# A change to a kernel

A Trainium2 kernel in Tile. Each change is traced through the code before it is run; then its result is given, and at the end why.

## The inputs

From the reference program:

~~~python
D_MODEL = 1024
BATCH = 1
SEQ = 2048
DEPTH = 1
N_MIXERS = 3
N_RWKV = (DEPTH + 2) // N_MIXERS
N_RET = (DEPTH + 1) // N_MIXERS
N_MOBA = DEPTH // N_MIXERS
RWKV_HEAD = 64
RWKV_HEADS = D_MODEL // RWKV_HEAD
RWKV_DECAY_LORA = 64
RWKV_AAA_LORA = 64
RWKV_GATE_LORA = 160
RWKV_GN_EPS = 64e-5
RET_HEADS = 4
RET_QK_DIM = D_MODEL // RET_HEADS
RET_V_DIM = 2 * D_MODEL // RET_HEADS
RET_CHUNK = 128
RET_ROPE_BASE = 10000.0
RET_GN_EPS = 1e-5
MOBA_HEADS = 16
MOBA_HEAD_DIM = D_MODEL // MOBA_HEADS
MOBA_BLOCK = 256
MOBA_TOPK = 3
MOBA_Q_CHUNK = 16
FFN_DIM = 2816
CONV_WIDTH = 3
LN_EPS = 1e-5
DEEPNORM_ALPHA = (2 * DEPTH) ** 0.25
DEEPNORM_BETA = (8 * DEPTH) ** -0.25
kernel_name = 'hybrid_rwkv7_retnet_moba_convffn'
~~~

The reference program's inputs, by name, type and shape:

~~~text
x: float32 [1, 2048, 1024]
rwkv_mix: float32 [1, 6, 1024]
rwkv_w_rkv: float32 [1, 3, 1024, 1024]
rwkv_w0: float32 [1, 1024]
rwkv_w1: float32 [1, 1024, 64]
rwkv_w2: float32 [1, 64, 1024]
rwkv_a0: float32 [1, 1024]
rwkv_a1: float32 [1, 1024, 64]
rwkv_a2: float32 [1, 64, 1024]
rwkv_g1: float32 [1, 1024, 160]
rwkv_g2: float32 [1, 160, 1024]
rwkv_k_k: float32 [1, 1024]
rwkv_k_a: float32 [1, 1024]
rwkv_r_k: float32 [1, 16, 64]
rwkv_gn_g: float32 [1, 1024]
rwkv_gn_b: float32 [1, 1024]
rwkv_w_o: float32 [1, 1024, 1024]
ret_w_in: float32 [0, 1024, 6144]
ret_gn_g: float32 [0, 2048]
ret_gn_b: float32 [0, 2048]
ret_w_o: float32 [0, 2048, 1024]
moba_w_qkv: float32 [0, 1024, 3072]
moba_w_o: float32 [0, 1024, 1024]
ffn_w_in: float32 [1, 1024, 5632]
ffn_conv_w: float32 [1, 3, 5632]
ffn_conv_b: float32 [1, 5632]
ffn_w_out: float32 [1, 2816, 1024]
ln1_g: float32 [1, 1024]
ln1_b: float32 [1, 1024]
ln2_g: float32 [1, 1024]
ln2_b: float32 [1, 1024]
~~~

## The kernel

This version passes the check below. Parts that the changes do not touch are left out, as marked.

~~~python
import heapq
import math
from collections import deque
from contextlib import ExitStack
import numpy as np
import concourse.bass as bass
import concourse.tile as tile
from concourse import mybir
F32 = mybir.dt.float32
F32R = mybir.dt.float32r
I32 = mybir.dt.int32
AF = mybir.ActivationFunctionType
OP = mybir.AluOpType
PSUM = bass.MemoryType.PSUM
DRAM = bass.MemoryType.DRAM
T, D, FF = 2048, 1024, 2816
NT = T // 128
KD = D // 128
# ... lines 19 to 27 left out
class Plan:
    def __init__(self, slots, fifo=False):
        self.free = dict(slots)
        self.fifo = fifo
        self.nodes = []
    def add(self, eng, dur, prio, fn, deps=(), take=(), give=(), lat=None):
        n = Node()
        n.eng, n.dur, n.prio, n.fn = eng, dur, prio, fn
        n.lat = {"PE": 0.2, "ACT": 0.25, "DVE": 0.13, "SP": 2.3}[eng] if lat is None else lat
        n.take, n.give = take, give
        n.deps = [d for d in deps if d is not None]
        n.outs, n.left, n.start = [], len(n.deps), None
        for d in n.deps:
            d.outs.append(n)
        self.nodes.append(n)
        return n
# ... lines 44 to 73 left out
                        out.append(n)
                        cnt += 1
                        heapq.heappush(ev, (now + n.dur, cnt, "e", n))
                        cnt += 1
                        heapq.heappush(ev, (now + n.dur + n.lat, cnt, "d", n))
                        break
                    skipped.append(x)
                for x in skipped:
                    heapq.heappush(q, x)
            if not ev:
                raise RuntimeError(f"no group can start: {self.free}")
            now = ev[0][0]
            while ev and ev[0][0] <= now + 1e-9:
                _, _, kind, n = heapq.heappop(ev)
                if kind == "d":
                    for s in n.give:
                        self.free[s] += 1
                    for m in n.outs:
                        m.left -= 1
                        if not m.left:
                            heapq.heappush(ready.setdefault(m.eng, []), (m.prio, idx[id(m)], m))
        self.span = now
        return out
class K:
    def __init__(self, tc, a, dbg=None):
        self.tc, self.nc, self.a, self.dbg = tc, tc.nc, a, dbg
        self.plan_only = False
    def ld(self, out, in_):
        return self.nc.sync.dma_start(out, in_)
    st = ld
    def mv(self, out, in_):
        return self.nc.gpsimd.dma_start(out, in_)
    def split(self, H, L, x):
        self.nc.scalar.activation(H, x, AF.Copy)
        self.nc.vector.tensor_tensor(L, x, H, op=OP.subtract)
    def mm3(self, ps, lH, lL, rH, rL, start, stop):
        nc = self.nc
        nc.tensor.matmul(ps, lH, rH, start=start, stop=False)
        nc.tensor.matmul(ps, lH, rL, start=False, stop=False)
# ... lines 113 to 123 stand in the diff
            nc.vector.scalar_tensor_tensor(out if i == 2 else y, w, 1.5, y, op0=OP.add, op1=OP.mult)
    def run(self, phases="ASWF", scratch=None):
        tc, nc, a = self.tc, self.nc, self.a
        with ExitStack() as ctx:
            dram = ctx.enter_context(tc.tile_pool(name="dram", bufs=1, space=DRAM))
            self.S = {}
            mk = scratch or (lambda shape, name: dram.tile(shape, F32, name=name))
            for t in range(NT):
                for q in ("vc", "vg", "gnbg", "Y"):
                    self.S[q, t] = mk([128, D], f"{q}_{t}")
                self.S["gs", t] = mk([128, 2, D], f"gs_{t}")
                for h in range(2):
                    s = mk([129, 5, 512], f"in_{t}_{h}")
                    self.S["in", t, h] = s[1:129]
                    for i, q in enumerate(("r", "kp", "kkn", "b", "th")):
                        self.S[q, t, h] = s[0:128, i] if q == "kkn" else s[1:129, i]
                    self.S["kk0", t, h] = s[128:129, 2]
                    c = slice(h * 512, h * 512 + 512)
                    for q in ("vc", "vg", "gnbg", "Y"):
                        self.S[q, t, h] = self.S[q, t][:, c]
                    self.S["gateg", t, h] = self.S["gs", t][:, 0, c]
                    self.S["svbg", t, h] = self.S["gs", t][:, 1, c]
            self.x1T = [dram.tile([128, KD, 512], F32, name=f"x1T_{b}") for b in range(T // 512)]
            self.xn1 = [dram.tile([128, D], F32, name=f"xn1_{t}") for t in range(NT)]
            self.NU = [dram.tile([64, 1024], F32, name=f"NU_{t}") for t in range(NT)]
            self.XD = [dram.tile([64, 1024], F32, name=f"XD_{t}") for t in range(NT)]
            top = ctx.enter_context(tc.tile_pool(name="top", bufs=1))
            self.ident = top.tile([128, 128], F32, name="ident")
            self.ld(self.ident, a["c_ident"])
            if "A" in phases:
                self.phase_a()
            if "S" in phases:
                self.phase_s()
            if "W" in phases:
# ... lines 158 to 165 stand in the diff
            E = lambda **kw: ctx.enter_context(tc.tile_pool(**kw))
            o = self.TA
            sl = o["slots"]
            cst = E(name="a_cst", bufs=1)
            wp = E(name="a_w", bufs=1)
            xp = E(name="a_x", bufs=sl["xT"])
            xh = E(name="a_xh", bufs=sl["xh"])
            wk = E(name="a_wk", bufs=2)
            sm = E(name="a_sm", bufs=2)
            pg = E(name="a_pg", bufs=sl["pg"], space=PSUM)
            ph = E(name="a_ph", bufs=sl["ph"], space=PSUM)
            plp = E(name="a_pl", bufs=sl["pl"], space=PSUM)
            TT = nc.vector.tensor_tensor
            STT = nc.vector.scalar_tensor_tensor
            CP = lambda out, in_, **kw: nc.scalar.activation(out, in_, AF.Copy, **kw)
            v8 = lambda ap: ap.rearrange("p (h i) -> p h i", i=64)
            bc8 = lambda ap: ap.unsqueeze(2).to_broadcast([128, 8, 64])
            ctx.enter_context(tc.manual_schedule())
            W = lambda tag: wk.tile([128, 512], F32, name=tag, tag=tag, bufs=sl[tag])
            pl = self.plan_a = Plan({**sl, **{f"W{h}{k}": 1 for h in range(2) for k in range(KD)}}, fifo=True)
            mb = lambda n: n * 4 / 2 ** 20
            def dma(prio, n, fn, deps=(), **kw):
                return pl.add("SP", max(0.5, 2.6 * mb(n)), prio, fn, deps, lat=2.2, **kw)
            mix = cst.tile([128, 6, KD], F32, name="mix")
            mix1 = cst.tile([128, 6, KD], F32, name="mix1")
            hid2s = [cst.tile([128, 256], F32R, name=f"hid2_{i}") for i in range(2)]
            junk = cst.tile([128, 64], F32, name="junk")
            def f_mix():
                self.ld(mix, a["mixT"])
            def f_init():
                nc.vector.tensor_scalar(mix1, mix, -1.0, 1.0, op0=OP.mult, op1=OP.add)
            def f_ones():
                ones = wk.tile([128, 256], F32, name="ones", tag="z", bufs=1)
                nc.vector.memset(ones, 1.0)
                for h2 in hid2s:
                    nc.vector.tensor_copy(h2[64:128], ones[64:128])
            n_mix = pl.add("DVE", 0.1, -100, f_init, [dma(-100, 6 * KD * 128, f_mix)])
            n_ones = pl.add("DVE", 0.7, -40, f_ones)
            C = {}
            prev = {}
            for sw, (q, wi, mm, ml) in enumerate((("k", 1, 2, 4), ("v", 2, 3, 5), ("r", 0, 0, 1))):
                base = sw * NT // 2 * o["g"]
                wt = base + o["wt"]
                M1 = 224 if q == "v" else 128
                l1 = a[{"k": "a1d", "v": "g1d", "r": "w1d"}[q]]
                def staged(prio, n, src, shape, tag="stg", **kw):
# ... lines 212 to 215 left out
                    return ref, dma(prio, n, fn, take=("stg",) + kw.get("take", ()))
                def two(prio, ref, n_ld, d, fH, fL, deps=()):
                    n1 = pl.add("ACT", 0.52 * d, prio, fH, [n_ld] + list(deps))
                    return pl.add("DVE", 0.6 * d, prio, fL, [n1], give=("stg",))
                l1n = []
                for k2 in range(KD // 2):
                    ref, n = staged(wt + 0.1 * k2 - 10, 256 * M1, l1[:, 2 * k2:2 * k2 + 2], [128, 2, M1],
                                    take=("l1",) if k2 == 0 else ())
                    def fH(ref=ref, k2=k2, sw=sw, M1=M1):
                        if k2 == 0:
                            for x in "HL":
                                C["l1" + x, sw] = cst.tile([128, KD, 224], F32R, name=f"l1{x}", tag=f"l1{x}")
                        CP(C["l1H", sw][:, 2 * k2:2 * k2 + 2, 0:M1], ref["t"])
# ... lines 229 to 231 left out
                    l1n.append(two(wt + 0.1 * k2 - 10, ref, n, M1 / 256, fH, fL, l1n[-1:]))
                wn = {}
                def weights(h):
                    for k in range(KD):
                        pr = wt + 0.1 * k + 10 * h
                        ref, n = staged(pr, 128 * 512, a["w_rkv"][wi, k * 128:(k + 1) * 128, h * 512:(h + 1) * 512],
                                        [128, 512], take=(f"W{h}{k}",))
                        def fH(ref=ref, h=h, k=k, sw=sw):
                            for x in "HL":
                                C[x, h, k, sw] = wp.tile([128, 512], F32R, name=f"W{x}{h}{k}")
                            CP(C["H", h, k, sw], ref["t"])
# ... lines 243 to 247 left out
                for h in range(2):
                    c = slice(h * 512, h * 512 + 512)
                    pr = wt + 5 + 10 * h
                    def alloc2(sw=sw):
                        C["l2", sw] = [cst.tile([128, D], F32R, name=f"l2{x}", tag=f"l2{x}") for x in "ABC"]
                    if q == "v":
                        ref, n = staged(pr, 128 * 512, a["g2"][0:128, c], [128, 512], take=() if h else ("l2",))
                        def fH(ref=ref, h=h, c=c, sw=sw, alloc2=alloc2):
                            if h == 0:
                                alloc2()
                            CP(C["l2", sw][0][:, c], ref["t"])
                        def fL(ref=ref, c=c, sw=sw):
                            TT(C["l2", sw][1][:, c], ref["t"], C["l2", sw][0][:, c], op=OP.subtract)
                        l2n.append(two(pr, ref, n, 1, fH, fL, l2n[-1:]))
                        ref, n = staged(pr + 0.1, 96 * 512, a["g2r"][:, c], [96, 512])
                        def fH(ref=ref, c=c, sw=sw):
                            CP(C["l2", sw][2][0:96, c], ref["t"])
                        def fL(ref=ref, c=c, sw=sw):
                            g = C["l2", sw][2]
                            TT(g[64:96, c], ref["t"][64:96], g[64:96, c], op=OP.subtract)
                        l2n.append(two(pr + 0.1, ref, n, 1, fH, fL, l2n[-1:]))
                    else:
                        nm = "a2" if q == "k" else "w2"
                        ref, n = staged(pr, 128 * 512, a[nm + "d"][:, c], [128, 512], take=() if h else ("l2",))
                        def fA(ref=ref, h=h, c=c, sw=sw, alloc2=alloc2):
                            if h == 0:
                                alloc2()
                            CP(C["l2", sw][0][:, c], ref["t"])
                        nA = pl.add("ACT", 0.52, pr, fA, [n] + l2n[-1:], give=("stg",))
                        ref, n = staged(pr + 0.1, 128 * 512, a[nm + "s"][:, c], [128, 512])
                        def fz(ref=ref):
                            ref["z"] = wk.tile([128, 512], F32R, name="l2z", tag="z", bufs=1)
                            CP(ref["z"], ref["t"])
                        def fB(ref=ref, c=c, sw=sw):
                            TT(C["l2", sw][1][:, c], ref["t"], ref["z"], op=OP.subtract)
                        def fb(ref=ref, c=c, sw=sw):
                            CP(C["l2", sw][1][64:65, c], ref["t"][64:65])
                        n1 = pl.add("ACT", 0.52, pr + 0.1, fz, [n, nA, n_ones], take=("z",))
                        n2 = pl.add("DVE", 0.6, pr + 0.1, fB, [n1], give=("z",))
                        l2n.append(pl.add("ACT", 0.4, pr + 0.1, fb, [n2], give=("stg",)))
                weights(1)
                rows = {"k": ("k_k", "k_a"), "v": ("gn_g", "gn_b"), "r": ("r_k",)}[q]
                def f_rows(sw=sw, rows=rows):
                    for i, nm in enumerate(rows):
                        C[nm] = cst.tile([128, D], F32, name=f"row_{nm}", tag=f"row{i}")
                        self.ld(C[nm], bc_rows(a[nm]))
                n_row = dma(wt + 8, 2 * 128 * D, f_rows, take=("row",))
                users = []
                G = T // 256
                for g in range(G):
                    gb = base + g * o["g"]
                    last = g == G - 1
                    X = {}
                    def f_x(X=X, g=g):
                        X["xT"] = xT = xp.tile([128, KD, 257], F32, name="xT")
                        if g == 0:
                            nc.gpsimd.memset(xT[:, :, 0:1], 0.0)
                            self.ld(xT[:, :, 1:257], a["xT"][:, :, 0:256])
                        else:
                            self.ld(xT, a["xT"][:, :, g * 256 - 1:g * 256 + 256])
                    n_x = dma(gb + o["ml"] + o["ldp"], 128 * KD * 257, f_x, take=("xT",))
                    def prep(tag, mi, pr, fin=(), X=X, n_x=n_x):
                        out = []
                        for u in range(4):
                            def f_t(u=u):
                                x = X[tag, u] = xp.tile([128, 2, 256], F32, name="xi", bufs=sl["xi"])
                                for j in range(2):
                                    k = u * 2 + j
                                    CP(x[:, j], X["xT"][:, k, 1:257], scale=mix1[:, mi, k:k + 1])
                            def f_xi(u=u):
                                x = X[tag, u]
                                for j in range(2):
                                    k = u * 2 + j
                                    STT(x[:, j], X["xT"][:, k, 0:256], mix[:, mi, k:k + 1], x[:, j],
                                        op0=OP.mult, op1=OP.add)
                            def f_H(u=u):
                                H = xh.tile([128, 2, 256], F32R, name="xiH")
                                L = xh.tile([128, 2, 256], F32R, name="xiL")
                                X[tag + "s", u] = (H, L)
                                CP(H, X[tag, u])
                            def f_L(u=u):
                                H, L = X[tag + "s", u]
                                TT(L, X[tag, u], H, op=OP.subtract)
                            p = pr + 0.2 * u
                            n1 = pl.add("ACT", 0.64, p, f_t, [n_x, n_mix] + out[-1:] * (u > 2), take=("xi",))
                            n2 = pl.add("DVE", 0.72, p, f_xi, [n1], give=fin if u == 3 else ())
                            n3 = pl.add("ACT", 0.52, p, f_H, [n2], take=("xh",))
                            out.append(pl.add("DVE", 0.6, p, f_L, [n3], give=("xi",)))
                        return out
                    pn = prep("l", ml, gb + o["ml"])
                    def f_l1(X=X, sw=sw, q=q):
                        hp = X["hp"] = ph.tile([128, 256], F32, name="hp")
                        lH, lL = C["l1H", sw], C["l1L", sw]
                        for k in range(KD):
                            H, L = X["ls", k // 2]
                            self.mm3(hp, lH[:, k, 0:128], lL[:, k, 0:128], H[:, k % 2], L[:, k % 2], k == 0, k == KD - 1)
                        if q == "v":
                            hr = X["hr"] = ph.tile([128, 256], F32, name="hr")
                            for k in range(KD):
                                H, L = X["ls", k // 2]
                                self.mm3(hr[0:96], lH[:, k, 128:224], lL[:, k, 128:224], H[:, k % 2], L[:, k % 2],
                                         k == 0, k == KD - 1)
                    lp = gb + o["l1"]
                    n_l1 = pl.add("PE", 5.2 if q == "v" else 2.6, lp, f_l1, pn + l1n, take=("ph",),
# ... lines 352 to 360 stand in the diff
                            CP(X["gH"], X["sg"])
                            CP(X["gR"], X["sr"])
                        def f_gl(X=X):
                            TT(X["gL"], X["sg"], X["gH"], op=OP.subtract)
                            TT(X["gR"][32:64], X["sr"][32:64], X["gR"][32:64], op=OP.subtract)
                        n_h = pl.add("ACT", 1.2, lp, f_sg, [n_l1], take=("hid",), give=("ph",))
                        n_hid = [pl.add("DVE", 0.65, lp, f_gl, [n_h])]
                    else:
# ... lines 369 to 375 stand in the diff
                            CP(X["hid"], hs)
                            X["h2"] = hid2s[g % 2]
                            CP(X["h2"][0:64], hs[0:64])
                        def f_hl(X=X):
                            TT(X["hid"][64:128], X["hs"][64:128], X["hid"][64:128], op=OP.subtract)
                        n_h = pl.add("ACT", 0.9, lp, f_hid, [n_l1, n_ones], take=("hid",), give=("ph",) if q == "r" else ())
                        n_hid = [n_h, pl.add("DVE", 0.35, lp, f_hl, [n_h], give=("ph",) if q == "k" else ())]
                    pn = prep("m", mm, gb + o["mm"], ("xT",))
                    for h in range(2):
                        c = slice(h * 512, h * 512 + 512)
                        hn, st = [], {}
                        for tl in range(2):
                            t = g * 2 + tl
                            ts = slice(tl * 128, tl * 128 + 128)
                            pr = gb + 5.6 * (2 * h + tl)
                            po = pr + 5.6 + o["post"]
                            Z = {}
                            rows_end = bool(last and h and tl)
                            def f_mm(X=X, Z=Z, ts=ts, sw=sw, h=h):
                                ps = Z["ps"] = pg.tile([128, 512], F32, name="ps")
                                for k in range(KD):
                                    H, L = X["ms", k // 2]
                                    self.mm3(ps, H[:, k % 2, ts], L[:, k % 2, ts], C["H", h, k, sw], C["L", h, k, sw],
                                             k == 0, k == KD - 1)
                            n_mm = pl.add("PE", 5.14, pr, f_mm, pn + [wn[h, k] for k in range(KD)], take=("pg",),
                                          give=(("xh",) * 4 if h and tl else ()) +
                                          (tuple(f"W{h}{k}" for k in range(KD)) if last and tl else ()))
                            def f_l2(X=X, Z=Z, ts=ts, sw=sw, c=c, q=q):
                                p2 = Z["p2"] = plp.tile([128, 512], F32, name="p2")
                                w = C["l2", sw]
                                if q == "v":
                                    nc.tensor.matmul(p2, X["gH"][:, ts], w[0][:, c], start=True, stop=False)
                                    nc.tensor.matmul(p2, X["gL"][:, ts], w[0][:, c], start=False, stop=False)
                                    nc.tensor.matmul(p2, X["gH"][:, ts], w[1][:, c], start=False, stop=False)
                                    nc.tensor.matmul(p2, X["gR"][:, ts], w[2][0:96, c], start=False, stop=True)
                                else:
                                    nc.tensor.matmul(p2, X["hid"][:, ts], w[0][:, c], start=True, stop=False)
                                    nc.tensor.matmul(p2, X["h2"][:, ts], w[1][:, c], start=False, stop=True)
                            n_l2 = pl.add("PE", 0.86 if q == "v" else 0.43, pr + 0.1, f_l2, n_hid + l2n, take=("pl",),
                                          give=(("hid",) if h and tl else ()) + (("l2",) if last and h and tl else ()))
                            def store(nm, src, deps, give, prio, t=t, h=h, extra=None):
                                def fn():
                                    s = src()
                                    self.st(self.S[nm, t, h], s)
                                    if extra:
                                        self.st(self.S[extra, t, h], s[0:1])
                                return dma(prio, 128 * 512, fn, deps, give=give)
                            if q == "k":
                                def f_av(Z=Z):
                                    Z["av"] = W("av")
                                    nc.scalar.activation(Z["av"], Z["p2"], AF.Sigmoid)
                                def f_w(Z=Z, c=c):
                                    Z["w"] = W("w")
                                    STT(Z["w"], Z["av"], -1.0, C["k_a"][:, c], op0=OP.add, op1=OP.mult)
                                def f_kp(Z=Z):
                                    Z["kp"] = W("kp")
                                    STT(Z["kp"], Z["w"], 1.0, Z["ps"], op0=OP.add, op1=OP.mult)
                                def f_kr(Z=Z, c=c):
                                    Z["kr"] = W("kr")
                                    TT(Z["kr"], Z["ps"], C["k_k"][:, c], op=OP.mult)
                                def f_ss(Z=Z, st=st, tl=tl):
                                    if tl == 0:
                                        st["ss"] = sm.tile([128, 2, 8], F32, name="ss")
                                    for i in range(8):
                                        nc.scalar.activation(junk, Z["kr"][:, 64 * i:64 * i + 64], AF.Square,
                                                             accum_out=st["ss"][:, tl, i:i + 1])
                                n_av = pl.add("ACT", 0.48, po, f_av, [n_l2], take=("av",), give=("pl",))
                                n_w = pl.add("DVE", 0.6, po, f_w, [n_av, n_row], take=("w",))
                                n_kr = pl.add("DVE", 0.6, po, f_kr, [n_mm, n_row], take=("kr",))
                                n_kp = pl.add("DVE", 0.6, po, f_kp, [n_w, n_mm, n_kr] + users * rows_end, take=("kp",),
                                              give=("w", "pg") + ("row",) * rows_end)
                                users += [n_kp] * last
                                store("kp", lambda Z=Z: Z["kp"], [n_kp], ("kp",), po + 1)
                                hn.append(pl.add("ACT", 1.95, po + 0.5, f_ss, [n_kr] + hn))
                                st[tl] = (Z, n_av, t, po, n_w, store)
                            elif q == "v":
                                def f_v(Z=Z):
                                    Z["v"] = W("av")
# ... lines 454 to 462 stand in the diff
                                    TT(v8(Z["vc"]), v8(Z["v"]), bc8(Z["mu"]), op=OP.subtract)
                                def f_vg(Z=Z):
                                    Z["vg"] = W("w")
                                    TT(Z["vg"], Z["v"], Z["p2"], op=OP.mult)
                                def f_gg(Z=Z, c=c):
                                    Z["gg"] = W("kp")
                                    TT(Z["gg"], Z["p2"], C["gn_g"][:, c], op=OP.mult)
                                def f_gb(Z=Z, c=c):
                                    Z["gb"] = W("kr")
                                    TT(Z["gb"], Z["p2"], C["gn_b"][:, c], op=OP.mult)
                                n_v = pl.add("ACT", 1.95, po, f_v, [n_mm], take=("av",), give=("pg",))
                                n_gg = pl.add("DVE", 0.6, po, f_gg, [n_l2, n_row], take=("kp",))
                                n_gb = pl.add("DVE", 0.6, po, f_gb, [n_l2, n_row, n_gg] + users * rows_end, take=("kr",),
                                              give=("row",) * rows_end)
                                users += [n_gb] * last
                                n_vg = pl.add("DVE", 0.6, po, f_vg, [n_v, n_gb], take=("w",), give=("pl",))
                                n_vc = pl.add("DVE", 0.8, po, f_vc, [n_v, n_vg], take=("kr",), give=("av",))
                                store("gateg", lambda Z=Z: Z["gg"], [n_gg], ("kp",), po + 1)
                                store("gnbg", lambda Z=Z: Z["gb"], [n_gb], ("kr",), po + 1)
                                store("vg", lambda Z=Z: Z["vg"], [n_vg], ("w",), po + 1)
                                store("vc", lambda Z=Z: Z["vc"], [n_vc], ("kr",), po + 1)
                            else:
                                def f_in(Z=Z, t=t, h=h):
                                    Z["kp"], Z["vg"], Z["gb"] = W("av"), W("kr"), W("av")
                                    self.ld(Z["kp"], self.S["kp", t, h])
                                    self.ld(Z["vg"], self.S["vg", t, h])
                                    self.ld(Z["gb"], self.S["gnbg", t, h])
                                def f_th(Z=Z):
                                    Z["th"] = W("w")
                                    nc.scalar.activation(Z["th"], Z["p2"], AF.Tanh, scale=0.5)
                                def f_r(Z=Z):
                                    Z["r"] = W("kp")
                                    CP(Z["r"], Z["ps"])
                                def f_w1(Z=Z, c=c):
                                    Z["sb"] = sm.tile([128, 8], F32, name="mu")
                                    TT(Z["kp"], Z["kp"], C["r_k"][:, c], op=OP.mult)
# ... lines 499 to 505 stand in the diff
                                    TT(Z["vg"], Z["vg"], Z["gb"], op=OP.add)
                                n_in = pl.add("SP", 1.9, pr - 6, f_in, take=("av", "kr", "av"), lat=2.3)
                                n_th = pl.add("ACT", 0.48, po, f_th, [n_l2], take=("w",), give=("pl",))
# ... lines 509 to 515 stand in the diff
                                store("r", lambda Z=Z: Z["r"], [n_r], ("kp",), po + 1)
                                store("svbg", lambda Z=Z: Z["vg"], [n_o2], ("kr",), po + 1)
                        if q == "k":
                            def f_rn(st=st):
                                s2 = st["ss"].rearrange("p a b -> p (a b)")
                                nc.vector.tensor_scalar(s2, s2, 1e-24, None, op0=OP.max)
                                st["rn"] = sm.tile([128, 2, 8], F32, name="rn")
                                self.rsqrt(sm, st["rn"].rearrange("p a b -> p (a b)"), s2, 16)
                            n_rn = pl.add("DVE", 1.55, st[1][3] + 1, f_rn, hn)
                            for tl in range(2):
                                Z, n_av, t, po, n_w, store = st[tl]
                                def f_kn(Z=Z, st=st, tl=tl):
                                    TT(v8(Z["kr"]), v8(Z["kr"]), bc8(st["rn"][:, tl]), op=OP.mult)
                                def f_bb(Z=Z):
                                    TT(Z["av"], Z["kr"], Z["av"], op=OP.mult)
                                n_kn = pl.add("DVE", 0.6, po + 2, f_kn, [n_rn])
                                n_bb = pl.add("DVE", 0.6, po + 2.1, f_bb, [n_kn, n_av, n_w])
                                s1 = store("kkn", lambda Z=Z: Z["kr"], [n_bb], ("kr",), po + 3, extra="kk0")
                                store("b", lambda Z=Z: Z["av"], [n_bb], ("av",), po + 3)
            if self.plan_only:
                return pl.order()
            for n in pl.order():
                n.fn()
    TS = dict(T=24.4, lds=-4.3, hs=4.7, inv=24.6, mrg=70.2, uv=0.0, st=54.9, cs=18.0,
              slots=dict(lds=2, pw=4, P=2, Pi=2, Pe=2, AR=3, BKn=3, Gm=3, PC=3, BKT=2, NUs=2, XU=2, XT=2, X11=1, mp=1,
                         FT=1, UV=2, pc=3, Yt=2))
    def phase_s(self):
        tc, nc, a = self.tc, self.nc, self.a
        with ExitStack() as ctx:
            E = lambda **kw: ctx.enter_context(tc.tile_pool(**kw))
            cst = E(name="s_cst", bufs=1)
            ldp = E(name="s_ld", bufs=2)
            wk = E(name="s_wk", bufs=2)
            ch3 = E(name="s_ch3", bufs=3)
            ch2 = E(name="s_ch2", bufs=2)
            sm = E(name="s_sm", bufs=2)
            pw = E(name="s_pw", bufs=4, space=PSUM)
            pm = E(name="s_pm", bufs=1, space=PSUM)
            pc = E(name="s_pc", bufs=3, space=PSUM)
            TT = nc.vector.tensor_tensor
            CP = lambda out, in_, **kw: nc.scalar.activation(out, in_, AF.Copy, **kw)
            MM = lambda out, l, r, **kw: nc.tensor.matmul(out, l, r, **{**dict(start=True, stop=True), **kw},
# ... lines 558 to 582 left out
            st = {"S0": sm.tile([128, 8, 64], F32, name="state")}
            nc.vector.memset(st["S0"], 0.0)
            V = {}
            o = self.TS
            pl = self.plan = Plan(o["slots"])
# ... lines 588 to 591 left out
            for t in range(NT):
                v = V[t] = {}
                b = t * o["T"]
                P = lambda off, b=b: b + off
                grams, pcs, ars = [], [], {}
                for h in range(2):
                    hb = b + h * o["hs"]
                    first = ("AR", "BKn", "Gm", "PC") if h == 0 else ()
                    def f_load(t=t, h=h):
                        l = tile_of(t, f"l{h}", ldp, [128, 5, 512], tag="lds")
                        self.ld(l, self.S["in", t, h])
                    n_l = pl.add("SP", 0.5, hb + o["lds"], f_load, take=("lds",), lat=5.2)
                    def f_cs(t=t, h=h, tri=None, nm=None):
                        ps = tile_of(t, (nm, h), pw, [128, 512], tag="pw")
                        MM(ps, tri, V[t][f"l{h}"][:, 4])
# ... lines 607 to 616 left out
                    def f_alloc(t=t):
# ... lines 618 to 620 left out
                        tile_of(t, "PC", sm, [128, 8, 2], bufs=3)
# ... lines 622 to 629 left out
                    n_M = pl.add("DVE", 0.6, hb + 0.5, f_M, [n_Pe], take=first, give=("Pe",))
                    if h == 0:
                        n_alloc = n_M
                    n_R = pl.add("DVE", 0.6, hb + 0.6, f_R, [n_P])
# ... lines 634 to 638 left out
                    def f_pc(t=t, h=h):
                        CP(V[t]["PC"][:, 4 * h:4 * h + 4], V[t]["pcp", h])
# ... lines 641 to 643 left out
                    for i, n_x in ((0, n_M), (1, n_R)):
                        def f_tr(t=t, h=h, i=i):
                            l = V[t][f"l{h}"]
                            ps = tile_of(t, ("tr", h, i), pw, [128, 4, 2, 64], tag="pw")
                            for p in range(4):
                                nc.tensor.transpose(ps[:, p].rearrange("q c t -> q (c t)"),
                                                    l[:, 2 - 2 * i, p * 128:(p + 1) * 128], self.ident)
                        def f_ar(t=t, h=h, i=i):
                            ps, AR = V[t]["tr", h, i], V[t]["AR"][:, :, 4 * h:4 * h + 4, i]
                            if i:
                                CP(AR.rearrange("q c p t -> q p c t"), ps)
                            else:
                                f = ps.rearrange("q p c t -> q p (c t)")
                                CP(AR[:, 0, :, 1:64], f[:, :, 0:63], scale=-1.0)
                                CP(AR[:, 1], f[:, :, 63:127], scale=-1.0)
                                CP(AR[:, 0, :, 0:1], f[:, :, 127:128], scale=-1.0)
# ... lines 660 to 664 left out
                    for c in range(2):
                        for part in range(2):
# ... lines 667 to 674 left out
                            n_bks.append(pl.add("DVE", 0.67, hb + 1.1 + c, f_bk, [n_Pi, n_alloc, n_R, n_M] +
                                                (n_bks + trs if last else []), give=("Pi", "lds") if last else ()))
                        def f_tb(t=t, h=h, c=c):
                            ps = tile_of(t, ("tb", h, c), pw, [128, 4, 128], tag="pw")
                            for p in range(4):
                                hd = 8 * h + 2 * p
                                nc.tensor.transpose(ps[:, p], V[t]["BKn"][:, c, hd:hd + 2].rearrange("q e i -> q (e i)"),
                                                    self.ident)
                        def f_bt(t=t, h=h, c=c):
                            x = V[t]["BKT", h, c] = BKTs[st_bkt[0] % 2]
                            st_bkt[0] += 1
                            for e in range(2):
                                CP(x[e][es(e)], V[t]["tb", h, c][es(e)])
# ... lines 688 to 690 left out
                        for e in range(2):
# ... lines 692 to 701 left out
                            grams.append(pl.add("DVE", 0.74, hb + 2.3 + c + 0.1 * e, f_gm, [n_g], give=("pw",)))
# ... lines 703 to 713 left out
                def f_xu(t=t):
                    x = tile_of(t, "XU", ch2, [128, 16, 32])
                    CP(x.rearrange("q m t -> q (m t)"), xui)
# ... lines 717 to 720 left out
                for s in range(31):
                    m, n = s // 2 + 1, 31 - s
                    def f_mul(t=t, s=s, m=m, n=n):
                        tmp = sm.tile([128, 144], F32, name="itmp")
# ... lines 725 to 731 left out
                    n1 = pl.add("DVE", d, ib + 0.5 * s, f_mul, prev)
                    prev = [pl.add("DVE", d, ib + 0.5 * s + 0.2, f_add, [n1], give=("NUs",) if s == 30 else ())]
# ... lines 734 to 736 left out
                def f_xt(t=t):
                    XT = V[t]["XT"] = XTs[t % 2]
# ... lines 739 to 756 left out
                def f_ft(t=t):
                    FT = tile_of(t, "FT", wk, [128, 2, 8, 32], bufs=1)
                    for e in range(2):
                        r = 64 * e + 32
                        CP(FT[r:r + 32], V[t]["mp1"][r:r + 32])
# ... lines 762 to 769 left out
                def f_x12(t=t):
                    for e in range(2):
                        r = 64 * e
                        CP(V[t]["XT"][r:r + 32, :, :, 32:64], V[t]["mp2"][r:r + 32])
                def f_ga(t=t):
                    for e in range(2):
                        CP(V[t]["Gm"][es(e), e, :, :, 0:64], V[t]["AR"][es(e), :, :, 0])
                mb = b + o["mrg"]
                n_x11 = pl.add("DVE", 0.6, mb, f_x11, [n_xt], take=("X11",))
# ... lines 779 to 790 left out
                for c in range(2):
                    sb = b + o["st"] + c * o["cs"]
                    def f_s0(t=t, c=c):
                        for e in range(2):
                            CP(eo(V[t]["UV"][:, c])[es(e), :, e], st["S0"][es(e)])
                    def f_z(t=t, c=c):
                        Z = tile_of(t, "Z", pc, [128, 8, 64], tag="pc")
# ... lines 798 to 800 left out
                    def f_zs(t=t):
                        x = tile_of(t, "Zs", wk, [128, 8, 64])
                        CP(x, V[t]["Z"])
# ... lines 804 to 808 left out
                    def f_su(t=t, c=c):
                        for e in range(2):
                            CP(eo(V[t]["UV"][:, c])[es(e), :, e], V[t]["SA"][es(e)])
# ... lines 812 to 821 left out
                    def f_w(t=t, c=c):
                        x = tile_of(t, "stmp", sm, [128, 8, 64], bufs=1)
                        TT(x, V[t]["dS"], st["S0"], op=OP.add)
                    def f_s1(t=t, c=c):
                        st["S0"] = sm.tile([128, 8, 64], F32, name="state")
# ... lines 827 to 832 left out
                    def f_yt(t=t, c=c):
                        if c == 0:
                            tile_of(t, "Yt", ch2, [128, 16, 64])
                        for e in range(2):
                            CP(eo(V[t]["Yt"])[es(c), :, e], V[t][f"Y{c}"][es(e)])
                    pre = prevS or []
                    n_s0 = pl.add("ACT", 1.04, sb, f_s0, pre + [n_uv])
                    n_z = pl.add("PE", 1.27, sb, f_z, [n_s0, n_ga], take=("pc",))
                    n_zs = pl.add("ACT", 0.48, sb, f_zs, [n_z], give=("pc",))
                    n_sa = pl.add("PE", 1.27, sb, f_sa, [n_zs, n_x12], take=("pc",), give=("XT",) if c else ())
                    n_su = pl.add("ACT", 0.96, sb, f_su, [n_sa], give=("pc",))
                    n_ds = pl.add("PE", 1.27, sb, f_ds, [n_su], take=("pc",))
                    n_y1 = pl.add("PE", 1.27, sb + 4, f_y1, pre + evs + ars[0], take=("pc",))
                    n_w = pl.add("DVE", 0.74, sb, f_w, [n_ds], give=("pc",))
                    n_s1 = pl.add("DVE", 0.6, sb, f_s1, [n_w, n_y1, n_s0] + pcs)
                    n_y2 = pl.add("PE", 1.27, sb + 4.5, f_y2, [n_su, n_y1], give=("AR", "BKn", "Gm", "PC", "UV") if c else ())
                    n_yt = pl.add("ACT", 0.96, sb + 5, f_yt, [n_y2], take=() if c else ("Yt",), give=("pc",))
# ... lines 850 to 857 left out
                pl.add("SP", 0.5, sb + 6, f_st, [n_yt], give=("Yt",), lat=3.0)
# ... lines 859 to 862 left out
    def ln(self, sm, out, x):
        nc = self.nc
        st = sm.tile([128, 2, 6], F32, name="bst")
        for h in range(2):
            nc.vector.bn_stats(st[:, h], x[:, h * 512:(h + 1) * 512])
        mv = sm.tile([128, 2], F32, name="bmv")
        nc.vector.bn_aggr(mv, st)
        ve = sm.tile([128, 1], F32, name="bve")
        nc.vector.tensor_scalar(ve, mv[:, 1:2], LN_EPS, None, op0=OP.add)
        rs = sm.tile([128, 1], F32, name="brs")
        self.rsqrt(sm, rs, ve, 1)
        nc.vector.tensor_scalar(out, x, mv[:, 0:1], rs, op0=OP.subtract, op1=OP.mult)
    def phase_w(self):
        tc, nc, a = self.tc, self.nc, self.a
        with ExitStack() as ctx:
            E = lambda **kw: ctx.enter_context(tc.tile_pool(**kw))
            cst = E(name="w_cst", bufs=1)
            wk = E(name="w_wk", bufs=2)
            sm = E(name="w_sm", bufs=2)
# ... lines 882 to 887 left out
            X = {}
# ... lines 889 to 896 left out
            def head_norm(t):
# ... lines 898 to 900 left out
                ss = sm.tile([128, 16], F32, name="ss")
                nc.vector.tensor_reduce(ss, v16(sq), mybir.AxisListType.X, OP.add)
                nc.vector.tensor_scalar(ss, ss, 1.0 / 64, GN_EPS, op0=OP.mult, op1=OP.add)
                rn = sm.tile([128, 16], F32, name="rn")
                self.rsqrt(sm, rn, ss, 16)
# ... lines 906 to 908 left out
            def transpose(t, src):
                ps = []
                for u in range(2):
                    ps.append(pw.tile([128, 4, 128], F32, name="tr"))
                    for j in range(4):
                        k = u * 4 + j
                        nc.tensor.transpose(ps[u][:, j], src[:, k * 128:(k + 1) * 128], self.ident)
                return ps
            def y_split(t):
# ... lines 918 to 920 left out
                for u, ps in enumerate(transpose(t, x["yg"])):
                    self.split(yH[:, u * 4:u * 4 + 4], yL[:, u * 4:u * 4 + 4], ps)
# ... lines 923 to 929 left out
            def norm(t):
                x = X[t]
                x["xn"] = wk.tile([128, D], F32, name="xn")
                self.ln(sm, x["xn"], x["xt"])
                self.st(self.xn1[t], x["xn"])
            def out(t):
                xT = wk.tile([128, KD, 128], F32, name="x1Ts")
                for u, ps in enumerate(transpose(t, X[t]["xn"])):
                    for j in range(4):
                        k = u * 4 + j
                        nc.scalar.activation(xT[:, k], ps[:, j], AF.Identity, bias=gb[:, 1, k:k + 1],
                                             scale=gb[:, 0, k:k + 1])
                self.st(self.x1T[t // 4][:, :, (t % 4) * 128:(t % 4) * 128 + 128], xT)
# ... lines 943 to 966 left out
    def phase_f(self):
        tc, nc, a = self.tc, self.nc, self.a
        with ExitStack() as ctx:
            E = lambda **kw: ctx.enter_context(tc.tile_pool(**kw))
# ... lines 971 to 976 left out
            sm = E(name="f_sm", bufs=2)
            pu = E(name="f_pu", bufs=4, space=PSUM)
            po = E(name="f_po", bufs=4, space=PSUM)
# ... lines 980 to 987 left out
            for dst, nm in ((ag, "ln1_g"), (ab, "ln1_b")):
                self.ld(dst, bc_rows(a[nm]))
                nc.scalar.activation(dst, dst, AF.Copy, scale=ALPHA)
            car = cst.tile([128, 2 * NF, 2], F32, name="car")
            nc.vector.memset(car, 0.0)
            for B in range(T // 512):
# ... lines 994 to 1000 left out
                acc = [po.tile([128, 512], F32, name="acc") for _ in range(4)]
                As, xrs = [], []
                def wout(f, h):
# ... lines 1004 to 1007 left out
                    for tl in range(4):
                        ts = slice(tl * 128, tl * 128 + 128)
                        self.mm3(acc[tl], As[f][0][:, ts], As[f][1][:, ts], H, L, f == 0, f == NF - 1)
                for f in range(NF):
                    cv = []
                    for j, fc in enumerate((f, NF + f)):
# ... lines 1014 to 1017 left out
                        ps = pu.tile([128, 512], F32, name="ps")
                        for k in range(KD):
                            self.mm3(ps, H[:, k], L[:, k], xs[k][0], xs[k][1], k == 0, k == KD - 1)
                        hb = wk.tile([128, 514], F32, name="hb")
                        nc.gpsimd.tensor_copy(hb[:, 0:2], car[:, fc])
                        nc.scalar.activation(hb[:, 2:514], ps, AF.Copy)
                        c = wk.tile([128, 512], F32, name=f"cv{j}")
                        nc.scalar.activation(c, ps, AF.Identity, bias=cw[:, fc, 3:4], scale=cw[:, fc, 2:3])
# ... lines 1026 to 1043 left out
                for h in range(2):
                    c = slice(h * 512, h * 512 + 512)
                    if h:
                        acc = [po.tile([128, 512], F32, name="acc") for _ in range(4)]
                        for f in range(NF):
                            wout(f, 1)
                    for tl in range(4):
                        TT(xrs[tl][:, c], xrs[tl][:, c], acc[tl], op=OP.add)
                for tl in range(4):
                    x = xrs[tl]
                    self.ln(sm, x, x)
# ... lines 1055 to 1057 left out
def layouts(i):
# ... lines 1059 to 1062 left out
    o["xT"] = c(x.T.reshape(KD, 128, T).transpose(1, 0, 2))
    o["mixT"] = c(i["rwkv_mix"][0].reshape(6, KD, 128).transpose(2, 0, 1))
    o["w_rkv"] = c(i["rwkv_w_rkv"][0])
    kp = lambda w: w.reshape(KD, 128, -1).transpose(1, 0, 2)
    for n, w in (("w1d", "rwkv_w1"), ("a1d", "rwkv_a1")):
        w = kp(i[w][0])
        o[n] = c(np.concatenate([w, w], -1))
    w = kp(i["rwkv_g1"][0])
# ... lines 1071 to 1087 left out
    same = (n[:, None] // 64) == (n[None, :] // 64)
# ... lines 1089 to 1120 left out
~~~

## The check

Each version is built for the chip and then run in the instruction-level simulator with its race detector on. The run must end, and the outputs must be finite and agree with the reference within bounds. A version can fail by a data race, a semaphore race, a deadlock, NaN or inf, wrong values, a read of memory that it has not written, or a refusal by the build. The simulator fills memory that was never written with NaN and refuses most reads of bytes that still belong to an earlier tile. Tile gives a tile its slot at its first write; tiles of one tag take their slots in the order in which the code first writes them, while other ready work may be reordered; a deadlock over slots is found when the kernel is built.

## Change 1, to the kernel above

~~~diff
--- before.py
+++ after.py
@@ -113,11 +113,11 @@
         nc.tensor.matmul(ps, lL, rH, start=False, stop=stop)
     def rsqrt(self, pool, out, x, n):
         nc = self.nc
-        t = pool.tile([128, n], I32, name=f"rsi{n}")
+        t = pool.tile([128, n], I32, name=f"rsi{n}", bufs=1)
         nc.vector.tensor_scalar(t, x.bitcast(I32), 1, None, op0=OP.arith_shift_right)
-        y = pool.tile([128, n], F32, name=f"rsy{n}")
+        y = pool.tile([128, n], F32, name=f"rsy{n}", bufs=1)
         nc.vector.tensor_scalar(y.bitcast(I32), t, -1.0, float(0x5F3759DF), op0=OP.mult, op1=OP.add)
-        w = pool.tile([128, n], F32, name=f"rsw{n}")
+        w = pool.tile([128, n], F32, name=f"rsw{n}", bufs=1)
         for i in range(3):
             nc.vector.tensor_tensor(w, y, y, op=OP.mult)
             nc.vector.scalar_tensor_tensor(w, w, -0.5, x, op0=OP.mult, op1=OP.mult)
@@ -158,8 +158,8 @@
                 self.phase_w()
             if "F" in phases:
                 self.phase_f()
-    TA = dict(g=26.0, ml=-16.0, l1=-7.0, mm=-8.0, post=1.0, wt=-30.0, ldp=-6.0,
-              slots=dict(stg=3, z=1, xT=2, xi=3, xh=10, pg=4, pl=2, ph=1, hid=2, av=4, kr=4, w=2, kp=2, l1=1, l2=1, row=1))
+    TA = dict(g=20.0, ml=-22.1, l1=-8.2, mm=-19.7, post=6.2, wt=-20.0, ldp=0.0,
+              slots=dict(stg=3, z=1, xT=2, xi=3, xh=11, pg=4, pl=2, ph=1, hid=2, av=4, kr=4, w=2, kp=2, l1=1, l2=1, row=1))
     def phase_a(self):
         tc, nc, a = self.tc, self.nc, self.a
         with ExitStack() as ctx:
@@ -352,9 +352,9 @@
                                   give=("xh",) * 4 + (("l1",) if last else ()))
                     if q == "v":
                         def f_sg(X=X):
-                            X["sg"] = sm.tile([128, 256], F32, name="sg")
+                            X["sg"] = sm.tile([128, 256], F32, name="sg", bufs=1)
                             nc.scalar.activation(X["sg"], X["hp"], AF.Sigmoid)
-                            X["sr"] = sm.tile([96, 256], F32, name="sr")
+                            X["sr"] = sm.tile([96, 256], F32, name="sr", bufs=1)
                             nc.scalar.activation(X["sr"], X["hr"][0:96], AF.Sigmoid)
                             X["gH"], X["gR"] = sm.tile([128, 256], F32R, name="gH"), sm.tile([96, 256], F32R, name="gR")
                             X["gL"] = sm.tile([128, 256], F32R, name="gL")
@@ -369,7 +369,7 @@
                         def f_hid(X=X, g=g, q=q):
                             hs = X["hp"]
                             if q == "r":
-                                hs = sm.tile([128, 256], F32, name="sg")
+                                hs = sm.tile([128, 256], F32, name="sg", bufs=1)
                                 nc.scalar.activation(hs, X["hp"], AF.Tanh)
                             X["hs"] = hs
                             X["hid"] = sm.tile([128, 256], F32R, name="gH")
@@ -454,9 +454,7 @@
                                     Z["mu"] = sm.tile([128, 8], F32, name="mu")
                                     for i in range(8):
                                         s = slice(64 * i, 64 * i + 64)
-                                        CPa(Z["v"][:, s], Z["ps"][:, s], Z["mu"][:, i:i + 1])
-                                def CPa(out, in_, acc):
-                                    nc.scalar.activation(out, in_, AF.Copy, accum_out=acc)
+                                        CP(Z["v"][:, s], Z["ps"][:, s], accum_out=Z["mu"][:, i:i + 1])
                                 def f_vc(Z=Z):
                                     Z["vc"] = W("kr")
                                     nc.vector.tensor_scalar(Z["mu"], Z["mu"], 1.0 / 64, None, op0=OP.mult)
@@ -499,7 +497,8 @@
                                 def f_w2(Z=Z):
                                     TT(Z["kp"], Z["kp"], Z["ps"], op=OP.mult)
                                 def f_sb(Z=Z):
-                                    nc.vector.tensor_reduce(Z["sb"], v8(Z["kp"]), mybir.AxisListType.X, OP.add)
+                                    for i in range(8):
+                                        CP(junk, Z["kp"][:, 64 * i:64 * i + 64], accum_out=Z["sb"][:, i:i + 1])
                                 def f_o1(Z=Z):
                                     TT(v8(Z["vg"]), v8(Z["vg"]), bc8(Z["sb"]), op=OP.mult)
                                 def f_o2(Z=Z):
@@ -509,7 +508,7 @@
                                 n_r = pl.add("ACT", 0.48, po, f_r, [n_mm], take=("kp",))
                                 n_w1 = pl.add("DVE", 0.6, po, f_w1, [n_in, n_row])
                                 n_w2 = pl.add("DVE", 0.6, po, f_w2, [n_w1, n_mm, n_r], give=("pg",))
-                                n_sb = pl.add("DVE", 0.6, po, f_sb, [n_w2])
+                                n_sb = pl.add("ACT", 1.95, po, f_sb, [n_w2])
                                 n_o1 = pl.add("DVE", 0.6, po, f_o1, [n_sb], give=("av",))
                                 n_o2 = pl.add("DVE", 0.6, po, f_o2, [n_o1], give=("av",))
                                 store("th", lambda Z=Z: Z["th"], [n_th], ("w",), po + 1)
~~~

### Trace

1. The diff in order.
 - `rsqrt`: `rsi`, `rsy` and `rsw` go to `bufs=1` in every `sm` pool that calls it.
 - `TA`: g, ml, l1, mm, post, wt and ldp change, and slot count `xh` goes from 10 to 11. This sets the planner order and the depth of tags `xiH` and `xiL`.
 - `f_sg`: `sg` and `sr` go to `bufs=1`.
 - `f_hid` (r sweep): the same tag `sg`, `bufs=1`.
 - `f_v`: `CPa` is replaced by `CP(..., accum_out=...)`.
 - `f_sb`: one DVE `tensor_reduce` becomes eight ACT copies into `junk` with an accumulator output into `Z["sb"]`.
 - `n_sb`: the engine goes from DVE to ACT, with duration 1.95.

2. `rsqrt` with one buffer. `t` is written and read by the first two DVE operations, and `w` and `y` are used only by DVE operations of the same call. Could a second call wait for something behind itself? The slot's last reader stands earlier on the same DVE queue, and Tile places the semaphore that the Trainium skill's VectorE page demands between dependent DVE operations. `out` and `x` keep their own tiles. In phases A and W n is 16, and in `ln` n is 1, so the tags differ by name. No wait points forward, so this closes.

3. Space, in bytes per partition, for phase A.
 - `top`: ident 512.
 - `a_cst`: mix 192, mix1 192, hid2 2048, junk 256, l1H and l1L 2×7168=14336, l2A/B/C 12288, row0 and row1 8192. Sum 37504.
 - `a_w`: 2 halves × 8 k × 2 parts × 2048 = 65536.
 - `a_x`: xT 2×8224=16448, xi 3×2048=6144. Sum 22592.
 - `a_xh`: 2 tags × 11 × 2048 = 45056 (was 40960).
 - `a_wk`: stg 3×2048 (its allocation line is left out; three slots are taken from `TA`), z 2048, av 4, kr 4, w 2, kp 2 at 2048 each. Sum 32768.
 - `a_sm`: sg 1024, sr 1024, gH, gR and gL at 2×1024 each = 6144, mu 64, ss 128, rn 128, rs* 192. Sum 8704.
 - Total: 512+37504+65536+22592+45056+32768+8704 = 212672.
 The SBUF page of the Trainium skill gives about 208 KiB usable, about 212,800 bytes. The margin is about 150 bytes. Without the `bufs=1` edits the total would be 214912, over the limit, so the edits pay for the new `xh` slot. Every size is a multiple of 32 bytes, so padding adds nothing. It fits, narrowly.

4. PSUM: `pg` 4, `ph` 1 with tags hp and hr, `pl` 2. That is 4+2+2 = 8 banks, unchanged.

5. `xh` = 11 in the planner. Each H step takes one. `n_l1` gives four and the last `n_mm` of a group gives four. First trip: l(0) takes 4 and m(0) takes 4, then l(1) takes 3 and waits for its fourth. Question: can partial holdings lock? l(0) is complete, so its `n_l1` runs and gives 4. m(0) is complete, so its matmuls run with pg and give 4. In a middle trip m(g-1) holds 4, l(g) holds at most 4, and 3 remain for m(g). m(g-1) needs nothing from m(g), so its four return. The pool has 11 buffers for each of the two tags, matching the count. No cycle by counting.

6. `sg` and `sr` with one buffer. `n_h` takes "hid", which has 2 slots, so two groups may be between `f_sg` and the final layer-2 matmul. `f_sg(g+1)` on ACT needs `f_gl(g)` on DVE to have read `sg` and `sr`. Could `f_sg(g+1)` be emitted before `f_gl(g)`? `ph` is given only when `n_h(g)` completes, and then `n_l1(g+1)` needs 5.2 of PE time before `n_h(g+1)` is ready. `f_gl(g)` is ready 0.25 after `n_h(g)`, with priority lp, lower than the post work's numbers. The forward wait would need more than 5 units of DVE delay, and then a DVE operation ahead that depends on a later ACT operation. In the r sweep the l1 time is 2.6 and `f_hl` has the same early priority. At the v to r change `sg` passes from the last `f_gl` to the first `f_hid` of r, later again. Nothing printed produces the inversion.

7. `f_v`: `CP = lambda out, in_, **kw: nc.scalar.activation(out, in_, AF.Copy, **kw)`, so `accum_out` passes through and the instruction is the one `CPa` issued. The printed use of `CPa` is gone with its definition. Closed.

8. `f_sb` operands. `junk` is [128, 64] F32, as is the slice of `Z["kp"]`; both are in SBUF. `Z["sb"]` is [128, 8], created in `f_w1`, so the name exists before `f_sb`. Trips i=0, 4 and 7 write columns 0, 4 and 7 and read kp columns 0, 256 and 448 through the next 64. All eight columns are written before `f_o1` reads `bc8(Z["sb"])`. The ScalarE page says the accumulator output adds the results along the free dim, so column i is the sum over head i, as the reduce over `v8` gave. `junk` is written only on ACT and never read.

9. Ordering around `f_sb`. `f_w2` on DVE writes kp, ACT reads it, and DVE `f_o1` reads `sb`. Tile tracks these accesses and places the waits; the planner has `n_sb` after `n_w2` and `n_o1` after `n_sb`. `av` for kp is given by `n_o1`, after the ACT read. Does `mu`, with two slots, suffice now that its first write is on ACT? `n_in` takes two of four "av", so two units are in flight. A third needs two returned; if they are `n_o1(n)` and `n_o1(n+1)`, both `sb` are already read. At most two `sb` are live. Closed.

10. `mu` in the v sweep. `n_v` takes one "av", so the av count alone would allow four units between `f_v` and `f_vc`, against two `mu` slots. With post at 6.2 the DVE work may come later relative to prep. For a hang, `f_v(n+2)` must be emitted before `f_vc(n)`, and DVE must hold, ahead of `f_vc(n)`, an operation fed by a later ACT operation. In steady state the matmuls are about 6 apart, so `f_v(n+2)` stands about 12 after `f_v(n)`, while `f_vc(n)` needs about 3. Even a burst gives 3.9 against 2.9. DVE load per v group is about 22 of 29 PE units, so a long delay is unlikely, though not excluded.

11. The sweep change to r. `n_in` has priority pr-6, so the first of r is at 314 while the last v units have po = 311.8, 317.4, 323 and 328.6. Before, 410 met a last po of 413.4, so the overlap grows from one unit to three. `f_in` reads t=0 rows stored in v's group 0, about 140 units earlier by priority, or, for kp, in the k sweep, earlier still, so the data is old enough. Could r's "av" holdings starve v's last units? That depends on how `fifo=True` orders takers, in lines left out. A plan that locks raises `RuntimeError` at the build. The printed lines do not establish one.

12. The weighing. Values are unchanged by the new sum, every new operand is legal, and space closes at 212672 of about 212,800. The remaining exposure is order: the `mu` depth in v and the slot overlap at the v to r change, neither shown to lock. The riskiest new access is the ACT write of `Z["sb"]`, closed by `take=("av", "kr", "av")` on `n_in` with `n_o1` giving av. The forecast is a pass, with a build-time deadlock as the leading alternative.

Verdict before the run: it passes the check (chance of passing: 77 in 100).

### Result

The version deadlocked.

~~~text
DeadlockException: Deadlock detected!
Tile mu_3757 (needed by I-3758, InstActivation from kernel.py::180) is waiting for a slot of tag 'mu' (without tag= or offset=, a tile's tag is its name) of pool 'a_sm' (bufs=2); all of that tag's slots are held by mu_3697, mu_3738.
Tile p2_3860 (needed by I-3861, InstMatmult from kernel.py::407) is waiting for a slot of tag 'p2' (without tag= or offset=, a tile's tag is its name) of pool 'a_pl' (bufs=2); all of that tag's slots are held by p2_3772, p2_3791.
If the tiles on a line above must be live at the same time, raise bufs= for their tag or give some of them another tag.
  line 1116, in kernel: with _tile.TileContext(nc) as tc:
~~~

## Trying a fix

Step 10 names this fault and discounts it: `mu_3757` is the third `f_v` write of tag `mu`, while `mu_3697` and `mu_3738` hold `bufs=2`. `p2_3860`, needed at the v branch's matmul, is stuck behind `p2_3772` and `p2_3791`. `mu` needs the four buffers that `av` admits.

~~~diff
--- before.py
+++ after.py
@@ -452,5 +452,5 @@
                                 def f_v(Z=Z):
                                     Z["v"] = W("av")
-                                    Z["mu"] = sm.tile([128, 8], F32, name="mu")
+                                    Z["mu"] = sm.tile([128, 8], F32, name="mu", bufs=4)
                                     for i in range(8):
                                         s = slice(64 * i, 64 * i + 64)
@@ -493,5 +493,5 @@
                                     CP(Z["r"], Z["ps"])
                                 def f_w1(Z=Z, c=c):
-                                    Z["sb"] = sm.tile([128, 8], F32, name="mu")
+                                    Z["sb"] = sm.tile([128, 8], F32, name="mu", bufs=4)
                                     TT(Z["kp"], Z["kp"], C["r_k"][:, c], op=OP.mult)
                                 def f_w2(Z=Z):
~~~

Each live v `mu` has one of four `av` units until `f_vc`, and each live r `sb` has one until `f_o1`, so four buffers also cover the change of sweep. Two more buffers of 32 bytes raise step 3's total from 212672 to 212736, below about 212,800. A wait over the single `sg`, or over `rn` in the k sweep, could still show as a second fault; neither is indicated by the message, so a pass is likely. Chance of passing: 85 in 100.

The patched version passed the check.

The run confirms that four `mu` buffers end the deadlock at the build; the patched version was not run on a chip. The patch cures the fault, adds no ordering and gives up no part of the change, only 64 bytes per partition of space. The `bufs=4` in `f_w1` shares the tag of the one in `f_v`, and no run tested either alone. Whether three buffers would do was not tried.

## Why change 1 failed

The deciding rule comes from the plan's own tokens: `n_v` takes one of four "av", returned by `n_vc`, while `mu` had two slots and no token. The passing kernel had the same two slots, and only its order protected it. There, the next group's preps started at 10 and 18 and the post work at 6.6. Under the new `TA` they start at -2.1 and 0.3, ahead of post work at 11.8. A third `f_v` that waits on ACT for a `mu` holds back every ACT operation behind it. If a DVE operation ahead of the first `f_vc` needs one of those, such as `f_L` of a prep needing its `f_H`, no slot is ever returned. The emitted order is not printed, so the prep's place in this cycle is inferred; the message shows only the two waits for slots.

On a chip. The build stops while the instructions are being ordered, so no program exists and nothing reaches a chip.

The trace in hindsight. Step 10 found the place and dismissed it: "a long delay is unlikely, though not excluded". It replaced a bound with average spacing ("about 12", "about 3") and never compared priorities under the new `TA`. Its 3 also left out `take=("w",)` on `n_vg` and `take=("kr",)` on `n_vc`. Those tokens return through stores with `lat=2.2`, and two "kr" are used per v unit.

The token test was open from the printed code: apart from the four "av", nothing in `n_v` waits for an earlier `n_vc`.

Step 12 then called the order "neither shown to lock" and forecast a pass. Step 9's "Closed" counts r units alone: at the v to r change, one r unit with two "av" and two v units with one each admit three `mu` tiles against two slots. Step 3's 212672 holds as a count of the printed tiles, which left room for the repair. Step 11's overlap at the v to r change was not what the message reports, and the patched version keeps those offsets. Step 6 says that `lp` is lower than the post work's numbers, but 20 - 8.2 = 11.8 ties with the first post number of the group before; the message names no `sg` or `sr`.

To carry over. When a change moves priorities in a planned schedule, compare each rotating tile's `bufs` with the number of units the plan's tokens admit between its first write and last read. Where `bufs` is smaller, compare the new priorities for an inversion rather than relying on average spacing.
